# A change to a kernel

A Trainium2 kernel in Tile for eight cores. Each change is traced through the code before it is run; then its result is given, and at the end why.

## The inputs

From the reference program:

~~~python
D_MODEL = 1024
BATCH = 1
SEQ = 512
DEPTH = 1
HEAD_DIM = 64
N_Q_HEADS = D_MODEL // HEAD_DIM
N_KV_HEADS = N_Q_HEADS // 4
D_CONV = D_MODEL
CONV_WIDTH = 3
WINDOW = 128
BLOCK = 128
D_FF = ((8 * D_MODEL // 3 + 127) // 128) * 128
EPS = 1e-6
SPLITS = [D_CONV, D_CONV, D_CONV,
          N_Q_HEADS * HEAD_DIM, N_KV_HEADS * HEAD_DIM, N_KV_HEADS * HEAD_DIM,
          D_MODEL, D_MODEL]
D_IN = sum(SPLITS)
kernel_name = "hybrid_gated_conv_swa_encoder_block"
_drawn_inputs = setup_float32
def setup_float32(seed: int = 0) -> dict:
    key = jax.random.key(0)
    ks = jax.random.split(key, 16)
    nrm = jax.random.normal
    f32 = jnp.float32
    L, D = DEPTH, D_MODEL
    return {
        "x": nrm(ks[0], (BATCH, SEQ, D), f32),
        "c": nrm(ks[1], (BATCH, D), f32),
        "w_ada": nrm(ks[2], (L, D, 6 * D), f32) * (0.5 * D ** -0.5),
        "b_ada": nrm(ks[3], (L, 6 * D), f32) * 0.01,
        "norm1_gain": 1.0 + 0.02 * nrm(ks[4], (L, D), f32),
        "w_in": nrm(ks[5], (L, D, D_IN), f32) * D ** -0.5,
        "conv_w": nrm(ks[6], (L, CONV_WIDTH, D_CONV), f32) * CONV_WIDTH ** -0.5,
        "q_gain": 1.0 + 0.02 * nrm(ks[7], (L, HEAD_DIM), f32),
        "k_gain": 1.0 + 0.02 * nrm(ks[8], (L, HEAD_DIM), f32),
        "sink": 0.5 * nrm(ks[9], (L, N_Q_HEADS), f32),
        "w_o": nrm(ks[10], (L, D, D), f32) * D ** -0.5,
        "norm2_gain": 1.0 + 0.02 * nrm(ks[11], (L, D), f32),
        "w_up": nrm(ks[12], (L, D, 2 * D_FF), f32) * D ** -0.5,
        "ffn_conv_w": nrm(ks[13], (L, CONV_WIDTH, D_FF), f32) * CONV_WIDTH ** -0.5,
        "ffn_conv_b": 0.01 * nrm(ks[14], (L, D_FF), f32),
        "w_down": nrm(ks[15], (L, D_FF, D), f32) * D_FF ** -0.5,
    }
def setup_float32(seed=0):
    import zlib
    import numpy as np
    out = dict(_drawn_inputs(seed))
    spreads = {}
    factors = {'b_ada': 4.606,
     'norm1_gain': 7.692,
     'q_gain': 200.0,
     'k_gain': 200.0,
     'sink': 8.0,
     'norm2_gain': 64.0,
     'ffn_conv_b': 200.0}
    for name, (base, spread) in spreads.items():
        noise = np.random.default_rng([zlib.crc32(name.encode()), seed]).standard_normal(out[name].shape)
        drawn = base * np.exp(spread * noise) if base else spread * noise
        out[name] = __import__('jax').numpy.asarray(drawn.astype(out[name].dtype))
    for name, factor in factors.items():
        out[name] = (out[name] * factor).astype(out[name].dtype)
    return out
def setup_inputs():
    return {k: jnp.asarray(v).astype(jnp.bfloat16) for k, v in setup_float32(0).items()}
~~~

## The kernel

This version passes the check below.

~~~python
import numpy as np
import ml_dtypes
from concourse import mybir
import concourse.bass as bass
ALL = ("core_a", "core_b", "hbm")
def input_shard_spec():
    return {
        "conv_w": (None, None, ALL),
        "sink": (None, ALL),
        "ffn_conv_w": (None, None, ALL),
        "ffn_conv_b": (None, ALL),
    }
def kernel(tc, ins, outs):
    nc = tc.nc
    bf = mybir.dt.bfloat16
    f32 = mybir.dt.float32
    A = mybir.AluOpType
    F = mybir.ActivationFunctionType
    EPS = 1e-6
    G8 = [list(range(8))]
    x, w_ada, w_in = ins["x"][0], ins["w_ada"][0], ins["w_in"][0]
    w_o, w_up, w_down = ins["w_o"][0], ins["w_up"][0], ins["w_down"][0]
    out = outs[0][0]
    q = np.arange(128)[:, None]
    j = np.arange(384)[None, :]
    dist = np.abs(q + 128 - j)
    nd = np.where(dist <= 128, -dist.astype(np.float32), np.float32(-1e32))
    sel = np.zeros((128, 128), np.float32)
    sel[0:64, 0:64] = sel[0:64, 64:128] = np.eye(64)
    cst_d = nc.inline_tensor(np.concatenate([np.eye(128, dtype=np.float32), sel, nd], 1).astype(ml_dtypes.bfloat16), name="cst")
    slopes = (2.0 ** (-8.0 * np.arange(1, 17) / 16)).astype(np.float32).reshape(8, 2)
    half = np.repeat([[1.0, 0.0], [0.0, 1.0]], 4, axis=0).astype(np.float32)
    sl_d = nc.inline_tensor(np.concatenate([slopes, half], 1), name="slopes")
    def after(inst, dep):
        tc.add_manual_dep(inst.ins, dep.ins.name,
                          mybir.DependencyInfo(mybir.DependencyClass.Sync, mybir.DependencyReason.DATA),
                          reason="keep the DMA queues free for the exchange")
    with tc.sbuf_pool(name="sb", bufs=1) as P, tc.psum_pool(name="ps", bufs=1) as PS, \
            tc.sbuf_pool(name="wk", bufs=2) as W:
        def bank(tag, shape=(128, 512), dt=f32):
            return PS.tile(list(shape), dt, name=tag, tag=tag, bufs={"mm": 3, "sc": 2, "pT": 1, "oT": 1, "sm": 1}[tag])
        mod1 = P.tile([128, 8, 2], f32, name="mod1")
        mod2 = P.tile([128, 8, 4], f32, name="mod2")
        zr = P.tile([128, 8, 128], bf, name="zr")
        hp = [P.tile([128, 8, 128], bf, name=f"hp{i}") for i in range(4)]
        sqr = P.tile([128, 8, 128], bf, name="sqr")
        actr = [P.tile([128, 8, 128], bf, name=f"actr{i}") for i in range(3)]
        fing = [P.tile([128, 8, 256], bf, name=f"fing{i}") for i in range(2)]
        bufs = [mod1, mod2, zr, sqr] + hp + actr + fing
        with tc.collective(replica_groups=G8, sems=13, shared_outs=[b[:] for b in bufs]) as cc, \
                tc.manual_schedule():
            sem = iter(cc.sems)
            def send(dst, src, how, pattern):
                s = next(sem)
                inc = cc.remote_dma_broadcast_einops(dst[:], src, remote_sem=s, **{how: pattern})
                trig = cc.last_trigger
                cc.wait_inc(s, inc, acquire=[dst[:]])
                return trig
            ld = nc.sync.dma_start
            gd = nc.gpsimd.dma_start
            xt = [P.tile([128, 1024], bf, name=f"xt{t}", tag=f"xtam{t}") for t in range(4)]
            prA = P.tile([8, 128], bf, name="prA")
            prN = P.tile([16, 128], bf, name="prN")
            prQ = P.tile([8, 128], bf, name="prQ")
            prB = P.tile([32, 128], bf, name="prB")
            nc.vector.memset(prB[:], 0.0)
            cst = P.tile([128, 640], bf, name="cst_sb")
            ident, sel2, negd = cst[:, 0:128], cst[0:64, 128:256], cst[:, 256:640]
            wada1 = P.tile([128, 8, 256], bf, name="wada1")
            nc.scalar.preload_act_table_set("natural_log_exp_and_others")
            nc.scalar.dma_start(out=prA[0:8, :], in_=ins["c"][0].rearrange("(k p) -> k p", p=128))
            for t in range(2):
                ld(out=xt[t][:], in_=x[t * 128:(t + 1) * 128, :])
            nc.scalar.dma_start(out=cst[:, 0:256], in_=cst_d[:, 0:256])
            pid = nc.sync.partition_id()
            ld(out=prN[8:10, :], in_=ins["b_ada"][0, bass.ds(pid * 256, 256)].rearrange("(k p) -> k p", p=128))
            ld(out=wada1[:], in_=w_ada[:, bass.ds(pid * 256, 256)].rearrange("(k p) c -> p k c", p=128))
            nc.scalar.dma_start(out=prN[0:8, :], in_=ins["norm1_gain"][0].rearrange("(k p) -> k p", p=128))
            for t in range(2, 4):
                ld(out=xt[t][:], in_=x[t * 128:(t + 1) * 128, :])
            sinkb = P.tile([128, 2], bf, name="sinkb")
            slp = P.tile([128, 4], f32, name="slp")
            for i, nm in enumerate(("q_gain", "k_gain")):
                gd(out=prQ[i:i + 1, :].rearrange("p (h c) -> p h c", h=2), in_=ins[nm][0:1, :].unsqueeze(1).to_broadcast([1, 2, 64]))
            gd(out=prQ[2:5, :], in_=ins["conv_w"][0])
            gd(out=sinkb[:], in_=ins["sink"][0:1, :].to_broadcast([128, 2]))
            pidg = nc.gpsimd.partition_id()
            gd(out=prB[8:12, :], in_=ins["b_ada"][0, bass.ds(pidg * 512 + 2048, 512)].rearrange("(k p) -> k p", p=128))
            gd(out=prB[0:4, :], in_=ins["norm2_gain"][0, bass.ds((pidg // 4) * 512, 512)].rearrange("(k p) -> k p", p=128))
            gd(out=slp[:], in_=sl_d[bass.ds(pidg, 1), :].to_broadcast([128, 4]))
            for jj in range(3):
                n = 128 if jj < 2 else 96
                gd(out=prB[12 + 3 * jj:15 + 3 * jj, 0:n], in_=ins["ffn_conv_w"][0, :, 128 * jj:128 * jj + n])
            gd(out=prB[21:23, :], in_=ins["ffn_conv_b"][0, 0:256].rearrange("(k p) -> k p", p=128))
            gd(out=prB[23:24, 0:96], in_=ins["ffn_conv_b"][0:1, 256:352])
            SEC = {"q": 3072, "cc": 1024, "cu": 2048, "cb": 0, "ga": 4608, "gb": 5632}
            win = {}
            def load_win(nm):
                win[nm] = P.tile([128, 8, 128], bf, name="w_" + nm)
                return ld(out=win[nm][:], in_=w_in[:, bass.ds(pid * 128 + SEC[nm], 128)].rearrange("(k p) c -> p k c", p=128))
            load_win("q")
            ld(out=cst[:, 256:640], in_=cst_d[:, 256:640])
            eps = P.tile([128, 1], f32, name="eps")
            nc.vector.memset(eps[:], EPS)
            ones = P.tile([128, 512], bf, name="ones")
            nc.vector.memset(ones[:], 1.0)
            oblk = P.tile([128, 128], bf, name="oblk")
            nc.vector.memset(oblk[:], 0.0)
            nc.vector.memset(oblk[0:64, 0:64], 1.0)
            nc.vector.memset(oblk[64:128, 64:128], 1.0)
            wps = bank("sm")
            for _ in range(7):
                nc.tensor.matmul(wps[:], lhsT=ones[:, 0:128], rhs=ones[:], start=True, stop=True)
            xT = P.tile([128, 8, 512], bf, name="xT")
            ss = P.tile([128, 8], f32, name="ss")
            rs = P.tile([128, 4], f32, name="rs")
            def sq_act(t):
                sq = W.tile([128, 512], bf, name="sqa")
                nc.scalar.activation(sq[:], xt[t][:, 0:512], F.Square, accum_out=ss[:, 2 * t:2 * t + 1])
            def sq_dve(t):
                sq = W.tile([128, 512], bf, name="sqv")
                nc.vector.tensor_tensor_reduce(sq[:], xt[t][:, 512:1024], xt[t][:, 512:1024], 1.0, 0.0, A.mult, A.add, ss[:, 2 * t + 1:2 * t + 2])
            def rstd1(t):
                nc.vector.tensor_tensor(ss[:, 2 * t:2 * t + 1], ss[:, 2 * t:2 * t + 1], ss[:, 2 * t + 1:2 * t + 2], op=A.add)
                nc.scalar.activation(rs[:, t:t + 1], ss[:, 2 * t:2 * t + 1], F.Ln, scale=1.0 / 1024, bias=eps[:])
                nc.scalar.activation(rs[:, t:t + 1], rs[:, t:t + 1], F.Exp, scale=-0.5)
            def norm(t):
                xn = W.tile([128, 1024], bf, name="xn")
                nc.vector.tensor_scalar(xn[:], xt[t][:], rs[:, t:t + 1], None, op0=A.mult)
                tp = (bank("mm", (128, 4, 128), bf), bank(("pT", "oT")[t % 2], (128, 4, 128), bf))
                for k in range(8):
                    nc.tensor.transpose(tp[k // 4][:, k % 4, :], xn[:, k * 128:(k + 1) * 128], ident)
                return tp
            def evac(t, tp):
                nc.vector.tensor_copy(xT[:, 0:4, t * 128:(t + 1) * 128], tp[0][:])
                nc.scalar.copy(xT[:, 4:8, t * 128:(t + 1) * 128], tp[1][:])
            def warm(k):
                wps = bank("sm")
                for _ in range(k):
                    nc.tensor.matmul(wps[:], lhsT=ones[:, 0:128], rhs=ones[:], start=True, stop=True)
            def matvec(wt, n, bada, name, tag="sc"):
                ps = bank(tag)
                for jj in range(n):
                    for k in range(8):
                        nc.tensor.matmul(ps[:, jj:jj + 1], lhsT=wt[:, k, jj * 128:(jj + 1) * 128], rhs=cact[:, k:k + 1],
                                         start=(k == 0), stop=(k == 7))
                ms = P.tile([128, n], f32, name=name)
                return ms, nc.vector.tensor_tensor(ms[:], ps[:, 0:n], bada, op=A.add)
            prAT = P.tile([128, 18], f32, name="prAT")
            cact = P.tile([128, 8], bf, name="cact")
            pps = bank("sc", (128, 32), bf)
            nc.tensor.transpose(pps[:, 0:8], prA[:], cst[0:8, 0:8])
            pn = bank("sc", (128, 32), bf)
            nc.tensor.transpose(pn[:, 0:10], prN[0:10, :], cst[0:10, 0:10])
            sq_act(0)
            sq_dve(0)
            sq_act(1)
            rstd1(0)
            nc.vector.tensor_copy(prAT[:, 0:8], pps[:, 0:8])
            ce = P.tile([128, 8], f32, name="ce")
            nc.scalar.activation(ce[:], prAT[:, 0:8], F.Exp, scale=-1.0)
            sq_dve(1)
            nc.vector.tensor_copy(prAT[:, 8:18], pn[:, 0:10])
            nc.vector.tensor_scalar(ce[:], ce[:], 1.0, None, op0=A.add)
            nc.vector.reciprocal(ce[:], ce[:])
            nc.vector.tensor_tensor(cact[:], ce[:], prAT[:, 0:8], op=A.mult)
            rstd1(1)
            tp0 = norm(0)
            ms1, ms1_op = matvec(wada1, 2, prAT[:, 16:18], "ms1")
            t_mod1 = send(mod1, ms1[:], "repeat", "R p f -> S p R f")
            tp1 = norm(1)
            sq_dve(2)
            nc.scalar.copy(xT[:, 4:8, 0:128], tp0[1][:])
            sq_act(2)
            rstd1(2)
            nc.vector.tensor_copy(xT[:, 0:4, 0:128], tp0[0][:])
            sq_dve(3)
            sq_act(3)
            warm(3)
            tp2 = norm(2)
            rstd1(3)
            evac(1, tp1)
            warm(2)
            tp3 = norm(3)
            evac(2, tp2)
            warm(2)
            evac(3, tp3)
            kvo = (pid // 2) * 64
            wkv = P.tile([128, 8, 2, 64], bf, name="w_kv")
            for r in range(2):
                d = ld(out=wkv[:, :, r, :], in_=w_in[:, bass.ds(kvo + 4096 + 256 * r, 64)].rearrange("(k p) c -> p k c", p=128))
                after(d, ms1_op)
            for nm in ("gb", "cc", "cu", "ga", "cb"):
                load_win(nm)
            wada2 = P.tile([128, 8, 512], bf, name="wada2")
            ld(out=wada2[:], in_=w_ada[:, bass.ds(pid * 512 + 2048, 512)].rearrange("(k p) c -> p k c", p=128))
            half_c = (pid // 4) * 512
            xo = P.tile([128, 512], bf, name="xo")
            ld(out=xo[:], in_=x[bass.ds((pid % 4) * 128, 128), bass.ds(half_c, 512)])
            wo = P.tile([128, 8, 512], bf, name="wo")
            for i in range(2):
                ld(out=wo[:, 4 * i:4 * i + 4, :], in_=w_o[i * 512:(i + 1) * 512, bass.ds(half_c, 512)].rearrange("(k p) c -> p k c", p=128))
            wua = P.tile([128, 8, 352], bf, name="wua")
            wug = P.tile([128, 8, 352], bf, name="wug")
            for wt, o in ((wua, 0), (wug, 2816)):
                for i in range(2):
                    ld(out=wt[:, 4 * i:4 * i + 4, :], in_=w_up[i * 512:(i + 1) * 512, bass.ds(pid * 352 + o, 352)].rearrange("(k p) c -> p k c", p=128))
            wd = [P.tile([128, 8, 512], bf, name=f"wd{i}") for i in range(3)]
            wdv = w_down.rearrange("(r f) c -> f r c", r=8)
            chunks = []
            for jj in range(3):
                n = 128 if jj < 2 else 96
                for r in range(0, 8, 2):
                    d = ld(out=wd[jj][:n, r:r + 2, :], in_=wdv[jj * 128:jj * 128 + n, r:r + 2, bass.ds(half_c, 512)])
                    if len(chunks) > 2:
                        after(d, chunks[-3])
                    chunks.append(d)
            m1 = mod1[:].rearrange("p r j -> p (r j)")
            a1 = P.tile([128, 8], f32, name="a1")
            nc.vector.scalar_tensor_tensor(a1[:], m1[:, 8:16], 1.0, prAT[:, 8:16], op0=A.add, op1=A.mult)
            hT = xT
            for k in range(8):
                if k in (2, 5):
                    nc.scalar.activation(hT[:, k, :], xT[:, k, :], F.Identity, scale=a1[:, k:k + 1], bias=m1[:, k:k + 1])
                else:
                    nc.vector.tensor_scalar(hT[:, k, :], xT[:, k, :], a1[:, k:k + 1], m1[:, k:k + 1], op0=A.mult, op1=A.add)
            def proj_mm(ps, lhs, ks=range(8)):
                for k in ks:
                    nc.tensor.matmul(ps[:], lhsT=lhs(k), rhs=hT[:, k, :], start=(k == 0), stop=(k == 7))
            def wl(nm):
                return lambda k: win[nm][:, k, :]
            ppq = bank("pT", (128, 32), bf)
            nc.tensor.transpose(ppq[:, 0:5], prQ[0:5, :], cst[0:5, 0:5])
            prQT = P.tile([128, 5], f32, name="prQT")
            nc.vector.tensor_copy(prQT[:], ppq[:, 0:5])
            cwf = prQT[:, 2:5]
            qkg = P.tile([128, 1], f32, name="qkg")
            nc.vector.scalar_tensor_tensor(qkg[:], prQT[:, 0:1], 0.125, prQT[:, 1:2], op0=A.mult, op1=A.mult)
            nsink = P.tile([128, 2], f32, name="nsink")
            nc.vector.tensor_scalar(nsink[:], sinkb[:], -1.0, None, op0=A.mult)
            bias = P.tile([128, 2, 384], f32, name="bias")
            for h in range(2):
                nc.vector.tensor_scalar(bias[:, h, :], negd, slp[:, h:h + 1], None, op0=A.mult)
            sbs = {}
            for n in range(3):
                w = 384 if n else 256
                sbs[n] = P.tile([128, 2, 385], f32, name=f"sbs{n}")
                nc.gpsimd.tensor_copy(sbs[n][:, :, w], nsink[:])
            sbs[3] = sbs[0]
            qps = bank("mm")
            proj_mm(qps, wl("q"))
            sqq = W.tile([128, 512], bf, name="sqt")
            nc.scalar.activation(sqq[:], qps[:], F.Square)
            kps = bank("mm")
            kvl = lambda k: wkv[:, k, :, :]
            proj_mm(kps, kvl, range(0, 3))
            qss = bank("sc")
            nc.tensor.matmul(qss[:], lhsT=oblk[:], rhs=sqq[:], start=True, stop=True)
            proj_mm(kps, kvl, range(3, 8))
            def rstd(pss):
                r = W.tile([128, 512], f32, name="rqk")
                nc.scalar.activation(r[:], pss[:], F.Ln, scale=1.0 / 64, bias=eps[:])
                nc.scalar.activation(r[:], r[:], F.Exp, scale=-0.5)
                return r
            rq = rstd(qss)
            sqk = W.tile([128, 512], bf, name="sqt")
            nc.scalar.activation(sqk[0:64, :], kps[0:64, :], F.Square)
            kvs = P.tile([128, 512], bf, name="kvs")
            nc.vector.tensor_copy(kvs[:], kps[:])
            qn = P.tile([128, 512], bf, name="qn")
            nc.vector.scalar_tensor_tensor(qn[:], qps[:], qkg[:], rq[:], op0=A.mult, op1=A.mult)
            gbp = bank("mm")
            proj_mm(gbp, wl("gb"), range(0, 2))
            kss = bank("sc")
            nc.tensor.matmul(kss[:], lhsT=ones[0:64, 0:128], rhs=sqk[0:64, :], start=True, stop=True)
            proj_mm(gbp, wl("gb"), range(2, 4))
            kd = bank("sc")
            nc.tensor.matmul(kd[:], lhsT=sel2, rhs=kvs[0:64, :], start=True, stop=True)
            vps = bank("pT", (128, 4, 64), bf)
            for t in range(4):
                nc.tensor.transpose(vps[:, t, :], kvs[64:128, t * 128:(t + 1) * 128], cst[64:128, 64:128])
            proj_mm(gbp, wl("gb"), range(4, 8))
            rk = rstd(kss)
            nc.scalar.preload_act_table(F.Tanh)
            vt = P.tile([128, 4, 64], bf, name="vt")
            nc.vector.tensor_copy(vt[:], vps[:])
            kn = P.tile([128, 512], bf, name="kn")
            nc.vector.tensor_tensor(kn[:], kd[:], rk[:], op=A.mult)
            st = {}
            def scores(n):
                k0, k1 = max(0, n - 1), min(3, n + 1)
                nk = k1 - k0 + 1
                w = nk * 128
                off = (k0 - (n - 1)) * 128
                m = W.tile([128, 2], f32, name="m")
                den = W.tile([128, 2], f32, name="den")
                p = W.tile([128, 2, 386], bf, name="p")
                for h in range(2):
                    sc = bank("sc")
                    nc.tensor.matmul(sc[:, 0:w], lhsT=qn[64 * h:64 * h + 64, n * 128:(n + 1) * 128],
                                     rhs=kn[64 * h:64 * h + 64, k0 * 128:k0 * 128 + w], start=True, stop=True)
                    nc.vector.tensor_tensor_reduce(sbs[n][:, h, 0:w], sc[:, 0:w], bias[:, h, off:off + w], -1.0,
                                                   nsink[:, h:h + 1], A.add, A.min, m[:, h:h + 1])
                st[n] = (k0, nk, p, den, m)
            def exps(n):
                k0, nk, p, den, m = st[n]
                w = nk * 128
                for h in range(2):
                    nc.scalar.activation(p[:, h, 0:w + 1], sbs[n][:, h, 0:w + 1], F.Exp, scale=-1.0, bias=m[:, h:h + 1], accum_out=den[:, h:h + 1])
            def pscale(n):
                k0, nk, p, den, m = st[n]
                nc.vector.reciprocal(den[:], den[:])
                for h in range(2):
                    nc.vector.tensor_scalar(p[:, h, 0:nk * 128], p[:, h, 0:nk * 128], den[:, h:h + 1], None, op0=A.mult)
            def ptrans(n):
                k0, nk, p, den, m = st[n]
                pT = bank("pT", (128, 2, 3, 128), bf)
                pTs = W.tile([128, 2, 3, 128], bf, name="pTs")
                for h in range(2):
                    for kb in range(nk):
                        nc.tensor.transpose(pT[:, h, kb, :], p[:, h, kb * 128:(kb + 1) * 128], ident)
                st[n] = (k0, nk, pTs, pT)
            def pcopy(n):
                k0, nk, pTs, pT = st[n]
                nc.scalar.copy(pTs[:, :, 0:nk, :], pT[:, :, 0:nk, :])
            z = P.tile([128, 2, 512], bf, name="z")
            z1 = P.tile([128, 512], f32, name="z1")
            z2 = P.tile([128, 512], f32, name="z2")
            tb = P.tile([128, 512], f32, name="tb")
            def pv(n):
                k0, nk, pTs, _ = st[n]
                oT = bank("oT", (128, 128))
                for h in range(2):
                    for kb in range(nk):
                        nc.tensor.matmul(oT[64 * h:64 * h + 64, :], lhsT=vt[:, k0 + kb, :],
                                         rhs=pTs[:, h, kb, :], start=(kb == 0), stop=(kb == nk - 1))
                st[n] = oT
            def gate(n):
                sl = slice(n * 128, (n + 1) * 128)
                nc.vector.scalar_tensor_tensor(z2[:, sl], tb[:, sl], 1.0, st[n][:], op0=A.add, op1=A.mult)
            nc.scalar.activation(tb[:], gbp[:], F.Tanh, scale=0.5)
            ccp, cup, gap, cbp = bank("mm"), None, None, None
            proj_mm(ccp, wl("cc"), range(0, 2))
            ppb = bank("sm", (128, 32), bf)
            nc.tensor.transpose(ppb[:, 0:24], prB[0:24, :], cst[0:24, 0:24])
            scores(0)
            exps(0)
            prBT = P.tile([128, 24], f32, name="prBT")
            nc.vector.tensor_copy(prBT[:], ppb[:, 0:24])
            g2n = prBT[:, 0:4]
            fcw = lambda n, tap, jj: prBT[0:n, 12 + 3 * jj + tap:13 + 3 * jj + tap]
            fcb = lambda n, jj: prBT[0:n, 21 + jj:22 + jj]
            proj_mm(ccp, wl("cc"), range(2, 6))
            scores(1)
            exps(1)
            proj_mm(ccp, wl("cc"), range(6, 8))
            pscale(0)
            cup = bank("mm")
            proj_mm(cup, wl("cu"), range(0, 3))
            scores(2)
            ptrans(0)
            pcopy(0)
            exps(2)
            ccs = P.tile([128, 512], f32, name="ccs")
            nc.scalar.copy(ccs[:], ccp[:])
            proj_mm(cup, wl("cu"), range(3, 6))
            pscale(1)
            pv(0)
            scores(3)
            proj_mm(cup, wl("cu"), range(6, 8))
            ptrans(1)
            pcopy(1)
            exps(3)
            gate(0)
            pscale(2)
            ms2, _ = matvec(wada2, 4, prBT[:, 8:12], "ms2", "sm")
            t_m2 = send(mod2, ms2[:], "repeat", "R p f -> S p R f")
            xop = bank("sm", (128, 4, 128), bf)
            for k in range(4):
                nc.tensor.transpose(xop[:, k, :], xo[:, k * 128:(k + 1) * 128], ident)
            xoT = P.tile([128, 4, 128], f32, name="xoT", tag="w_q")
            nc.scalar.copy(xoT[:], xop[:])
            gap = bank("mm")
            proj_mm(gap, wl("ga"), range(0, 3))
            pv(1)
            ptrans(2)
            u = P.tile([128, 512], f32, name="u")
            nc.vector.tensor_tensor(u[:], cup[:], ccs[:], op=A.mult)
            cv = P.tile([128, 512], f32, name="cv")
            nc.scalar.activation(cv[:], u[:], F.Copy, scale=cwf[:, 1:2])
            pcopy(2)
            gate(1)
            pscale(3)
            proj_mm(gap, wl("ga"), range(3, 8))
            pv(2)
            ptrans(3)
            nc.vector.scalar_tensor_tensor(cv[:, 1:512], u[:, 0:511], cwf[:, 0:1], cv[:, 1:512], op0=A.mult, op1=A.add)
            nc.vector.scalar_tensor_tensor(cv[:, 0:511], u[:, 1:512], cwf[:, 2:3], cv[:, 0:511], op0=A.mult, op1=A.add)
            gate(2)
            ta = P.tile([128, 512], f32, name="ta")
            nc.scalar.activation(ta[:], gap[:], F.Tanh, scale=0.5)
            pcopy(3)
            wv_ = P.tile([128, 512], f32, name="wv_", tag="ccs")
            nc.vector.scalar_tensor_tensor(wv_[:], ta[:], 1.0, cv[:], op0=A.add, op1=A.mult)
            cbs = []
            for i in range(2):
                cbp = bank("mm", (128, 256))
                for k in range(8):
                    nc.tensor.matmul(cbp[:], lhsT=win["cb"][:, k, :], rhs=hT[:, k, i * 256:i * 256 + 256], start=(k == 0), stop=(k == 7))
                    if i == 0 and k == 3:
                        pv(3)
                        gate(3)
                cbs.append(cbp)
            warm(4)
            m2 = mod2[:].rearrange("p r j -> p (r j)")
            sh2 = P.tile([128, 8], bf, name="sh2")
            nc.vector.tensor_copy(sh2[:], m2[:, 8:16])
            m2h = m2.rearrange("p (s h b) -> p s h b", s=4, h=2)
            mo = P.tile([128, 4, 4], f32, name="mo")
            nc.vector.tensor_scalar(mo[:], m2h[:, :, 0, :], slp[:, 2:3], None, op0=A.mult)
            nc.vector.scalar_tensor_tensor(mo[:], m2h[:, :, 1, :], slp[:, 3:4], mo[:], op0=A.mult, op1=A.add)
            g1h = P.tile([128, 4], f32, name="g1h")
            nc.vector.tensor_scalar(g1h[:], mo[:, 0, :], 0.5, None, op0=A.mult)
            a2 = P.tile([128, 4], f32, name="a2")
            nc.vector.scalar_tensor_tensor(a2[:], mo[:, 2, :], 1.0, g2n, op0=A.add, op1=A.mult)
            g1a = P.tile([128, 4], f32, name="g1a")
            nc.vector.tensor_tensor(g1a[:], g1h[:], a2[:], op=A.mult)
            xoa = P.tile([128, 4, 128], f32, name="xoa", tag="w_kv")
            nc.gpsimd.tensor_tensor(xoa[:], xoT[:], a2[:].unsqueeze(2).to_broadcast([128, 4, 128]), op=A.mult)
            for i in range(2):
                sl = slice(i * 256, i * 256 + 256)
                nc.vector.tensor_tensor(z1[:, sl], cbs[i][:], wv_[:, sl], op=A.mult)
                nc.vector.tensor_tensor(z[:, 0, sl], z1[:, sl], z2[:, sl], op=A.add)
                nc.scalar.copy(z[:, 1, sl], z[:, 0, sl])
            t_z = send(zr, z[:].rearrange("p d (g t) -> p (d g) t", g=4), "rearrange", "R p S t -> S p R t")
            nc.scalar.preload_act_table_set("natural_log_exp_and_others")
            NB = [128, 128, 96]
            shp = bank("sm")
            for gi, wt in ((0, wua), (1, wug)):
                for jj in range(3):
                    n = NB[jj]
                    for k in range(8):
                        nc.tensor.matmul(shp[0:n, gi * 3 + jj:gi * 3 + jj + 1], lhsT=wt[:, k, jj * 128:jj * 128 + n], rhs=sh2[:, k:k + 1],
                                         start=(k == 0), stop=(k == 7))
            x1 = P.tile([128, 4, 128], f32, name="x1", tag="w_gb")
            sq1 = P.tile([128, 4, 128], f32, name="sq1")
            sqb = P.tile([128, 128], bf, name="sqb")
            yps = []
            for b in range(4):
                yp = bank(("mm", "mm", "mm", "pT")[b], (128, 128))
                for r in range(8):
                    nc.tensor.matmul(yp[:], lhsT=wo[:, r, b * 128:(b + 1) * 128], rhs=zr[:, r, :], start=(r == 0), stop=(r == 7))
                hs = P.tile([128, 128], bf, name=f"hs{b}")
                nc.vector.scalar_tensor_tensor(hs[:], yp[:], g1a[:, b:b + 1], xoa[:, b, :], op0=A.mult, op1=A.add)
                send(hp[b], hs[:], "repeat", "R p t -> S p R t")
                nc.vector.scalar_tensor_tensor(x1[:, b, :], yp[:], g1h[:, b:b + 1], xoT[:, b, :], op0=A.mult, op1=A.add)
                nc.scalar.activation(sq1[:, b, :], x1[:, b, :], F.Square)
            nc.vector.tensor_tensor(sq1[:, 0, :], sq1[:, 0, :], sq1[:, 1, :], op=A.add)
            nc.vector.tensor_tensor(sq1[:, 0, :], sq1[:, 0, :], sq1[:, 2, :], op=A.add)
            nc.vector.tensor_tensor(sqb[:], sq1[:, 0, :], sq1[:, 3, :], op=A.add)
            send(sqr, sqb[:], "repeat", "R p t -> S p R t")
            shb = P.tile([128, 6], f32, name="shb")
            for c0, c1, n in ((0, 2, 128), (2, 3, 96), (3, 5, 128), (5, 6, 96)):
                nc.vector.tensor_copy(shb[0:n, c0:c1], shp[0:n, c0:c1])
            bt = P.tile([128, 3], f32, name="bt")
            am = [P.tile([128, 514], f32, name=f"am{jj}", tag=f"xtam{jj}") for jj in range(3)]
            for jj in range(3):
                n = NB[jj]
                nc.vector.tensor_tensor(bt[0:n, jj:jj + 1], fcw(n, 0, jj), fcw(n, 1, jj), op=A.add)
                nc.vector.tensor_tensor(bt[0:n, jj:jj + 1], bt[0:n, jj:jj + 1], fcw(n, 2, jj), op=A.add)
                nc.vector.tensor_tensor(bt[0:n, jj:jj + 1], bt[0:n, jj:jj + 1], shb[0:n, jj:jj + 1], op=A.mult)
                nc.vector.tensor_tensor(bt[0:n, jj:jj + 1], bt[0:n, jj:jj + 1], fcb(n, jj), op=A.add)
                nc.vector.tensor_scalar(am[jj][0:n, 0:1], shb[0:n, jj:jj + 1], -1.0, None, op0=A.mult)
                nc.vector.tensor_scalar(am[jj][0:n, 513:514], shb[0:n, jj:jj + 1], -1.0, None, op0=A.mult)
            NB = [128, 128, 96]
            KS = (0, 4, 1, 5, 2, 6, 3, 7)
            def up_mm(ps, wt, jj, ks):
                n = NB[jj]
                for k in ks:
                    nc.tensor.matmul(ps[0:n, :], lhsT=wt[:, k, jj * 128:jj * 128 + n], rhs=hp[k % 4][:, 4 * (k // 4):4 * (k // 4) + 4, :],
                                     start=(k == KS[0]), stop=(k == KS[-1]))
            r2f = P.tile([128, 512], f32, name="r2f")
            gl, at = {}, {}
            def a_mul(ps, jj):
                n = NB[jj]
                nc.vector.tensor_tensor(am[jj][0:n, 1:513], ps[0:n, :], r2f[0:n, :], op=A.mult)
            ats, t2s = {}, {}
            def a_tap(jj, dve=False):
                n = NB[jj]
                ats[jj] = P.tile([128, 512], f32, name=f"at{jj}", tag=("z1", "z2", "ta")[jj])
                t2s[jj] = P.tile([128, 512], f32, name=f"t2{jj}", tag=("w_cc", "w_cu", "w_ga")[jj])
                nc.scalar.activation(ats[jj][0:n, :], am[jj][0:n, 1:513], F.Identity, scale=fcw(n, 1, jj), bias=bt[0:n, jj:jj + 1])
                if dve:
                    nc.vector.scalar_tensor_tensor(ats[jj][0:n, :], am[jj][0:n, 2:514], fcw(n, 2, jj), ats[jj][0:n, :], op0=A.mult, op1=A.add)
                    return
                nc.scalar.activation(t2s[jj][0:n, :], am[jj][0:n, 2:514], F.Copy, scale=fcw(n, 2, jj))
                nc.gpsimd.tensor_tensor(ats[jj][0:n, :], ats[jj][0:n, :], t2s[jj][0:n, :], op=A.add)
            def a_gelu(jj):
                n = NB[jj]
                nc.vector.scalar_tensor_tensor(ats[jj][0:n, :], am[jj][0:n, 0:512], fcw(n, 0, jj), ats[jj][0:n, :], op0=A.mult, op1=A.add)
                gl[jj] = P.tile([128, 512], f32, name=f"gl{jj}", tag=("u", "cv", "tb")[jj])
                nc.scalar.activation(gl[jj][0:n, :], ats[jj][0:n, :], F.Gelu_apprx_tanh)
            act = [P.tile([128, 2, 512], bf, name=f"act{i}") for i in range(3)]
            nc.gpsimd.memset(act[2][96:128, :, :], 0.0)
            def g_post(ps, jj):
                n = NB[jj]
                gm = W.tile([128, 512], f32, name="gm", tag="rqk")
                nc.vector.tensor_tensor(gm[0:n, :], ps[0:n, :], r2f[0:n, :], op=A.mult)
                for i in range(2):
                    sl = slice(i * 256, i * 256 + 256)
                    nc.vector.scalar_tensor_tensor(act[jj][0:n, 0, sl], gm[0:n, sl], shb[0:n, 3 + jj:4 + jj], gl[jj][0:n, sl], op0=A.add, op1=A.mult)
                    nc.scalar.copy(act[jj][0:n, 1, sl], act[jj][0:n, 0, sl])
                return send(actr[jj], act[jj][:].rearrange("p d (g t) -> p (d g) t", g=4), "rearrange", "R p S t -> S p R t")
            ap = [bank("mm") for _ in range(3)]
            for i in range(4):
                for jj in range(3):
                    up_mm(ap[jj], wua, jj, KS[2 * i:2 * i + 2])
            g0, g1 = bank("sc"), bank("sc")
            up_mm(g0, wug, 0, KS[0:2])
            ssp = bank("oT")
            for i in range(2):
                nc.tensor.matmul(ssp[:], lhsT=ones[:, 0:128], rhs=sqr[:, 4 * i:4 * i + 4, :], start=(i == 0), stop=(i == 1))
            nc.scalar.activation(r2f[:], ssp[:], F.Ln, scale=1.0 / 1024, bias=eps[:])
            nc.scalar.activation(r2f[:], r2f[:], F.Exp, scale=-0.5)
            nc.scalar.preload_act_table(F.Gelu_apprx_tanh)
            up_mm(g0, wug, 0, KS[2:8])
            up_mm(g1, wug, 1, KS)
            a_mul(ap[0], 0)
            a_mul(ap[1], 1)
            a_mul(ap[2], 2)
            a_tap(0, True)
            a_tap(1)
            a_gelu(0)
            g_post(g0, 0)
            a_tap(2)
            a_gelu(1)
            g_post(g1, 1)
            a_gelu(2)
            g2p = bank("mm")
            up_mm(g2p, wug, 2, KS)
            g_post(g2p, 2)
            def down(tag, jj, ps=None, bs=range(4)):
                ps = bank(tag, (128, 4, 128)) if ps is None else ps
                n = NB[jj]
                for b in bs:
                    for r in range(8):
                        nc.tensor.matmul(ps[:, b, :], lhsT=wd[jj][0:n, r, b * 128:(b + 1) * 128], rhs=actr[jj][0:n, r, :],
                                         start=(r == 0), stop=(r == 7))
                return ps
            def down_add(ps, dst, bs=range(4)):
                for b in bs:
                    nc.vector.scalar_tensor_tensor(dst[:, b, :], ps[:, b, :], mo[:, 3, b:b + 1], x1[:, b, :], op0=A.mult, op1=A.add)
            x2 = P.tile([128, 4, 128], bf, name="x2")
            def finish(ps, i):
                down_add(ps, x2, (2 * i, 2 * i + 1))
                fp = bank("pT", (128, 2, 128), bf)
                for b in range(2):
                    nc.tensor.transpose(fp[:, b, :], x2[:, 2 * i + b, :], ident)
                fin = P.tile([128, 256], bf, name=f"fin{i}")
                nc.vector.tensor_copy(fin[:], fp[:].rearrange("p i c -> p (i c)"))
                send(fing[i], fin[:], "repeat", "R p f -> S p R f")
                for d in range(2):
                    c0 = d * 512 + i * 256
                    ld(out=out[:, c0:c0 + 256].rearrange("(g t) c -> t g c", g=4), in_=fing[i][:, 4 * d:4 * d + 4, :])
            for jj in range(2):
                down_add(down("mm", jj), x1)
            e0 = down("sc", 2, bs=(0, 1))
            e1 = down("sm", 2, bs=(2, 3))
            finish(e0, 0)
            finish(e1, 1)
~~~

## The check

Each version is built for the chip and then run in the instruction-level simulator with its race detector on. The run must end, and the outputs must be finite and agree with the reference within bounds. A version can fail by a data race, a semaphore race, a deadlock, NaN or inf, wrong values, a read of memory that it has not written, or a refusal by the build. The simulator fills memory that was never written with NaN and refuses most reads of bytes that still belong to an earlier tile. Tile gives a tile its slot at its first write; tiles of one tag take their slots in the order in which the code first writes them, while other ready work may be reordered; a deadlock over slots is found when the kernel is built.

## Change 1, to the kernel above

~~~diff
--- before.py
+++ after.py
@@ -120,19 +120,23 @@
             def sq_dve(t):
                 sq = W.tile([128, 512], bf, name="sqv")
                 nc.vector.tensor_tensor_reduce(sq[:], xt[t][:, 512:1024], xt[t][:, 512:1024], 1.0, 0.0, A.mult, A.add, ss[:, 2 * t + 1:2 * t + 2])
+            def ssum(t):
+                nc.vector.tensor_tensor(ss[:, 2 * t:2 * t + 1], ss[:, 2 * t:2 * t + 1], ss[:, 2 * t + 1:2 * t + 2], op=A.add)
             def rstd1(t):
-                nc.vector.tensor_tensor(ss[:, 2 * t:2 * t + 1], ss[:, 2 * t:2 * t + 1], ss[:, 2 * t + 1:2 * t + 2], op=A.add)
                 nc.scalar.activation(rs[:, t:t + 1], ss[:, 2 * t:2 * t + 1], F.Ln, scale=1.0 / 1024, bias=eps[:])
                 nc.scalar.activation(rs[:, t:t + 1], rs[:, t:t + 1], F.Exp, scale=-0.5)
-            def norm(t):
+            def xnorm(t):
                 xn = W.tile([128, 1024], bf, name="xn")
                 nc.vector.tensor_scalar(xn[:], xt[t][:], rs[:, t:t + 1], None, op0=A.mult)
+                return xn
+            def xtrans(t, xn):
                 tp = (bank("mm", (128, 4, 128), bf), bank(("pT", "oT")[t % 2], (128, 4, 128), bf))
                 for k in range(8):
                     nc.tensor.transpose(tp[k // 4][:, k % 4, :], xn[:, k * 128:(k + 1) * 128], ident)
                 return tp
-            def evac(t, tp):
+            def evac_v(t, tp):
                 nc.vector.tensor_copy(xT[:, 0:4, t * 128:(t + 1) * 128], tp[0][:])
+            def evac_s(t, tp):
                 nc.scalar.copy(xT[:, 4:8, t * 128:(t + 1) * 128], tp[1][:])
             def warm(k):
                 wps = bank("sm")
@@ -155,6 +159,7 @@
             sq_act(0)
             sq_dve(0)
             sq_act(1)
+            ssum(0)
             rstd1(0)
             nc.vector.tensor_copy(prAT[:, 0:8], pps[:, 0:8])
             ce = P.tile([128, 8], f32, name="ce")
@@ -164,27 +169,34 @@
             nc.vector.tensor_scalar(ce[:], ce[:], 1.0, None, op0=A.add)
             nc.vector.reciprocal(ce[:], ce[:])
             nc.vector.tensor_tensor(cact[:], ce[:], prAT[:, 0:8], op=A.mult)
+            ssum(1)
             rstd1(1)
-            tp0 = norm(0)
+            tp0 = xtrans(0, xnorm(0))
+            xn1 = xnorm(1)
+            sq_dve(2)
             ms1, ms1_op = matvec(wada1, 2, prAT[:, 16:18], "ms1")
             t_mod1 = send(mod1, ms1[:], "repeat", "R p f -> S p R f")
-            tp1 = norm(1)
-            sq_dve(2)
-            nc.scalar.copy(xT[:, 4:8, 0:128], tp0[1][:])
+            tp1 = xtrans(1, xn1)
+            evac_s(0, tp0)
             sq_act(2)
+            ssum(2)
             rstd1(2)
-            nc.vector.tensor_copy(xT[:, 0:4, 0:128], tp0[0][:])
+            evac_v(0, tp0)
+            sq_act(3)
             sq_dve(3)
-            sq_act(3)
             warm(3)
-            tp2 = norm(2)
+            tp2 = xtrans(2, xnorm(2))
+            ssum(3)
             rstd1(3)
-            evac(1, tp1)
+            evac_s(1, tp1)
+            evac_v(1, tp1)
+            warm(1)
+            tp3 = xtrans(3, xnorm(3))
+            evac_v(2, tp2)
+            evac_s(2, tp2)
             warm(2)
-            tp3 = norm(3)
-            evac(2, tp2)
-            warm(2)
-            evac(3, tp3)
+            evac_v(3, tp3)
+            evac_s(3, tp3)
             kvo = (pid // 2) * 64
             wkv = P.tile([128, 8, 2, 64], bf, name="w_kv")
             for r in range(2):
@@ -220,7 +232,7 @@
             nc.vector.scalar_tensor_tensor(a1[:], m1[:, 8:16], 1.0, prAT[:, 8:16], op0=A.add, op1=A.mult)
             hT = xT
             for k in range(8):
-                if k in (2, 5):
+                if k in (6, 7):
                     nc.scalar.activation(hT[:, k, :], xT[:, k, :], F.Identity, scale=a1[:, k:k + 1], bias=m1[:, k:k + 1])
                 else:
                     nc.vector.tensor_scalar(hT[:, k, :], xT[:, k, :], a1[:, k:k + 1], m1[:, k:k + 1], op0=A.mult, op1=A.add)
@@ -442,6 +454,7 @@
                     for k in range(8):
                         nc.tensor.matmul(shp[0:n, gi * 3 + jj:gi * 3 + jj + 1], lhsT=wt[:, k, jj * 128:jj * 128 + n], rhs=sh2[:, k:k + 1],
                                          start=(k == 0), stop=(k == 7))
+            warm(4)
             x1 = P.tile([128, 4, 128], f32, name="x1", tag="w_gb")
             sq1 = P.tile([128, 4, 128], f32, name="sq1")
             sqb = P.tile([128, 128], bf, name="sqb")
@@ -455,15 +468,18 @@
                 send(hp[b], hs[:], "repeat", "R p t -> S p R t")
                 nc.vector.scalar_tensor_tensor(x1[:, b, :], yp[:], g1h[:, b:b + 1], xoT[:, b, :], op0=A.mult, op1=A.add)
                 nc.scalar.activation(sq1[:, b, :], x1[:, b, :], F.Square)
-            nc.vector.tensor_tensor(sq1[:, 0, :], sq1[:, 0, :], sq1[:, 1, :], op=A.add)
-            nc.vector.tensor_tensor(sq1[:, 0, :], sq1[:, 0, :], sq1[:, 2, :], op=A.add)
+                if b > 1:
+                    nc.vector.tensor_tensor(sq1[:, 0, :], sq1[:, 0, :], sq1[:, b - 1, :], op=A.add)
             nc.vector.tensor_tensor(sqb[:], sq1[:, 0, :], sq1[:, 3, :], op=A.add)
             send(sqr, sqb[:], "repeat", "R p t -> S p R t")
             shb = P.tile([128, 6], f32, name="shb")
             for c0, c1, n in ((0, 2, 128), (2, 3, 96), (3, 5, 128), (5, 6, 96)):
                 nc.vector.tensor_copy(shb[0:n, c0:c1], shp[0:n, c0:c1])
             bt = P.tile([128, 3], f32, name="bt")
-            am = [P.tile([128, 514], f32, name=f"am{jj}", tag=f"xtam{jj}") for jj in range(3)]
+            am = [P.tile([128, 514], f32 if jj else bf, name=f"am{jj}", tag=f"xtam{jj}") for jj in range(3)]
+            dg = P.tile([128, 3, 128], bf, name="dg")
+            for tap in range(3):
+                nc.gpsimd.tensor_scalar(dg[:, tap, :], ident, fcw(128, tap, 0), None, op0=A.mult)
             for jj in range(3):
                 n = NB[jj]
                 nc.vector.tensor_tensor(bt[0:n, jj:jj + 1], fcw(n, 0, jj), fcw(n, 1, jj), op=A.add)
@@ -515,24 +531,28 @@
             for i in range(4):
                 for jj in range(3):
                     up_mm(ap[jj], wua, jj, KS[2 * i:2 * i + 2])
+                if i == 2:
+                    ssp = bank("oT")
+                    for d in range(2):
+                        nc.tensor.matmul(ssp[:], lhsT=ones[:, 0:128], rhs=sqr[:, 4 * d:4 * d + 4, :], start=(d == 0), stop=(d == 1))
+                    nc.scalar.activation(r2f[:], ssp[:], F.Ln, scale=1.0 / 1024, bias=eps[:])
+                    nc.scalar.activation(r2f[:], r2f[:], F.Exp, scale=-0.5)
+                    nc.scalar.preload_act_table(F.Gelu_apprx_tanh)
             g0, g1 = bank("sc"), bank("sc")
-            up_mm(g0, wug, 0, KS[0:2])
-            ssp = bank("oT")
-            for i in range(2):
-                nc.tensor.matmul(ssp[:], lhsT=ones[:, 0:128], rhs=sqr[:, 4 * i:4 * i + 4, :], start=(i == 0), stop=(i == 1))
-            nc.scalar.activation(r2f[:], ssp[:], F.Ln, scale=1.0 / 1024, bias=eps[:])
-            nc.scalar.activation(r2f[:], r2f[:], F.Exp, scale=-0.5)
-            nc.scalar.preload_act_table(F.Gelu_apprx_tanh)
-            up_mm(g0, wug, 0, KS[2:8])
-            up_mm(g1, wug, 1, KS)
+            up_mm(g0, wug, 0, KS)
             a_mul(ap[0], 0)
             a_mul(ap[1], 1)
             a_mul(ap[2], 2)
-            a_tap(0, True)
             a_tap(1)
-            a_gelu(0)
+            up_mm(g1, wug, 1, KS[0:4])
+            cps = bank("oT")
+            for tap in range(3):
+                nc.tensor.matmul(cps[:], lhsT=dg[:, tap, :], rhs=am[0][:, tap:tap + 512], start=(tap == 0), stop=(tap == 2))
+            gl[0] = P.tile([128, 512], f32, name="gl0", tag="u")
+            nc.scalar.activation(gl[0][:], cps[:], F.Gelu_apprx_tanh, bias=bt[:, 0:1])
+            up_mm(g1, wug, 1, KS[4:8])
+            a_tap(2)
             g_post(g0, 0)
-            a_tap(2)
             a_gelu(1)
             g_post(g1, 1)
             a_gelu(2)
~~~

### Trace

1. The diff by hunk.
 - Hunk 1 splits `rstd1` into `ssum` plus `rstd1`, `norm` into `xnorm` plus `xtrans`, and `evac` into `evac_v` plus `evac_s` (tags `xn`, `mm`, `pT`, `oT`).
 - Hunks 2 and 3 reorder the calls over the four token tiles and change `warm(2)` to `warm(1)` before tile 3.
 - Hunk 4 moves the ACT share of the `hT` loop from k = 2, 5 to k = 6, 7.
 - Hunk 5 adds `warm(4)` after the `shp` matmuls (tag `sm`).
 - Hunk 6 moves the `sq1` additions into the `b` loop, makes `am[0]` bf16 and adds `dg`, [128,3,128] bf16.
 - Hunk 7 moves `ssp` (tag `oT`) inside the `ap` loop, replaces the taps of block 0 by three matmuls into `cps` (tag `oT`), and allocates `gl[0]` under tag `u`.

2. Split of the norms. Does each `rstd1(t)` still follow its sum? `ssum(0); rstd1(0)`, then `ssum(1)`, `ssum(2)` and `ssum(3)` each stand before the matching `rstd1`. `ssum(2)` reads columns 4 and 5, written by `sq_act(2)` and the earlier `sq_dve(2)`. `ssum(3)` follows `sq_act(3)` and `sq_dve(3)`. Every sum has both writers ahead of it.

3. Slots in the norm phase. `xn` has two buffers: `xn0` and `xn1` are taken, and `xn2` needs the transposes of tile 0, which `xtrans(0, xnorm(0))` issued long before. `mm` has three banks: tiles 0, 1 and 2 fill them, and tile 3 needs `evac_v(0, tp0)`, which stands before it. `pT` for tile 2 needs `evac_s(0, tp0)`, also before it. `oT` for tile 3 needs `evac_s(1, tp1)`, which the new order places before `xtrans(3, ...)`. `warm` on `sm` has no reader to wait for. No cycle arises here even with every queue in written order.

4. `hT` loop. Each k in 0..7 is written once, with the same formula on ACT or DVE: `scale=a1`, `bias=m1`. The in-place write reads the same `xT[:, k, :]`. Only the engine changes.

5. Running sum of squares. For b = 2 the line adds `sq1[:, 1]` into `sq1[:, 0]`; for b = 3 it adds `sq1[:, 2]`; the later line adds `sq1[:, 3]` into `sqb`. All four terms appear once, and each square is issued on ACT in an earlier trip, so DVE has no later instruction to wait for.

6. Block 0 convolution as matmuls. With `dg[k, tap, m] = ident[k, m] * fcw[k]`, the product gives row m the value fcw[m] · am[m, tap + i]. Taps 0, 1, 2 read columns 0:512, 1:513, 2:514, the same neighbours as the removed `am[..., 0:512]`, `1:513` and `2:514`. Column 0 and column 513 are written by `tensor_scalar(am[jj][0:n, 0:1], ...)` and its twin, and 1:513 by `a_mul(ap[0], 0)`, all before the first matmul. The bias `bt[:, 0:1]` replaces the Identity bias. Both matmul operands are bf16, and one output row is 512 fp32 columns, exactly one bank. GpSimd reads only SBUF (`ident`, `prBT`), which respects its lack of a PSUM port. `am[0]` in bf16 costs a rounding of the order that `hp` and `actr` already take. Values agree.

7. `oT` in hunk 7. `ssp` is read by the Ln activation, and `cps` is first written after that activation in the code. ACT needs only `sqr` for it, which was sent after the four `hp` sends, none of which depends on the `up_mm` calls. The wait on `sqr` ahead of `hp[3]`'s matmuls delays PE but forms no circle. `g1` (an `sc` bank) and `cps` are open at once but lie in different banks, so one group's `first_mm` cannot clear the other's bits. `gl[0]` under `u` comes after `u`'s last read by the `cv` lines. `g_post(g0, 0)` waits for `gl[0]`, which waits for `cps` and `a_mul(ap[0], 0)`, earlier on DVE.

8. `warm(4)` in hunk 5. What holds the `sm` bank at that point? `bank` gives `"sm": 1`, one buffer. The holder is `shp = bank("sm")`, filled by the 48 matmuls just before. Its readers are `nc.vector.tensor_copy(shb[0:n, c0:c1], shp[0:n, c0:c1])`, printed after the whole `b` loop and after `send(sqr, ...)`. The new call runs `wps = bank("sm")` and writes it with a matmul, so that first write must wait until `shp` is released, that is, until those four copies are done.

9. Can the copies run before the warm matmuls? On DVE, in written order, the first trip has `nc.vector.scalar_tensor_tensor(hs[:], yp[:], ...)` for b = 0. It reads `yp`, filled by PE matmuls placed after `warm(4)`. The chain is: the first warm matmul waits for the `shb` copies; the copies stand behind `hs0`..`hs3`, the `x1` updates and the `sq1` additions on DVE; `hs0` waits for `yp` of b = 0; those matmuls stand behind `warm(4)` on PE. The Trainium skill states that MATMULs start and complete in program order and that the VectorE queue is strict FIFO, so neither engine skips the block at run time. The circle closes.

10. Could build-time ordering break it? The code is inside `tc.manual_schedule()`, which points to the written order being kept. If ready work were still allowed past a blocked instruction, the `yp` matmuls could be placed before `warm(4)`, the copies would then run, and the circle would vanish. The printed lines do not define that call beyond its name. The other `sm` uses fit a written order: `ppb` is copied before `ms2`'s matvec, `xop` before the earlier `warm(4)`, and `shp` before `e1`. Only the new call takes the bank ahead of its previous tile's readers.

11. Weighing. The norm reorder, the running sum, `dg` and the moved `ssp` all close. The remaining fault is the single `sm` buffer: it is met before any `yp` matmul, on every run that keeps the written order. The forecast is a deadlock over that slot, found by the build, with the remaining doubt lying in whether the scheduler may move the `yp` work ahead.

Verdict before the run: it deadlocks (chance of passing: 17 in 100).

### Result

The version deadlocked.

~~~text
concourse.bass_interp.DeadlockException: Deadlock detected!
Tile sm_736 (needed by I-737, InstMatmult from kernel.py::144) is waiting for a slot of tag 'sm' (without tag= or offset=, a tile's tag is its name) of pool 'ps' (bufs=1); all of that tag's slots are held by sm_687.
If the tiles on a line above must be live at the same time, raise bufs= for their tag or give some of them another tag.
Core 0, ins I-738, InstMatmult from kernel.py::144 deadlocked waiting for instruction I-737, InstMatmult from kernel.py::144 to start in instruction I-738
Core 0, ins I-739, InstMatmult from kernel.py::144 deadlocked waiting for instruction I-738, InstMatmult from kernel.py::144 to start in instruction I-739
Core 0, ins I-745, InstMatmult from kernel.py::465 deadlocked waiting for instruction I-740, InstMatmult from kernel.py::144 to start in instruction I-745
Core 0, ins I-746, InstMatmult from kernel.py::465 deadlocked waiting for instruction I-745, InstMatmult from kernel.py::465 to start in instruction I-746
Core 0, ins I-747, InstMatmult from kernel.py::465 deadlocked waiting for instruction I-746, InstMatmult from kernel.py::465 to start in instruction I-747
Core 0, ins I-751, InstMatmult from kernel.py::465 deadlocked waiting for instruction I-750, InstMatmult from kernels/tile_own_a
~~~

## Trying a fix

Steps 8 and 9 found it: sm_736, needed by I-737, is the added warm(4)'s tile, and sm_687, holding the slot, is shp. I-745 at line 465, a yp matmul, waits for I-740, the last warm matmul. The shb copies must stand before warm(4).

~~~diff
--- before.py
+++ after.py
@@ -455,4 +455,7 @@
                         nc.tensor.matmul(shp[0:n, gi * 3 + jj:gi * 3 + jj + 1], lhsT=wt[:, k, jj * 128:jj * 128 + n], rhs=sh2[:, k:k + 1],
                                          start=(k == 0), stop=(k == 7))
+            shb = P.tile([128, 6], f32, name="shb")
+            for c0, c1, n in ((0, 2, 128), (2, 3, 96), (3, 5, 128), (5, 6, 96)):
+                nc.vector.tensor_copy(shb[0:n, c0:c1], shp[0:n, c0:c1])
             warm(4)
             x1 = P.tile([128, 4, 128], f32, name="x1", tag="w_gb")
@@ -473,7 +476,4 @@
             nc.vector.tensor_tensor(sqb[:], sq1[:, 0, :], sq1[:, 3, :], op=A.add)
             send(sqr, sqb[:], "repeat", "R p t -> S p R t")
-            shb = P.tile([128, 6], f32, name="shb")
-            for c0, c1, n in ((0, 2, 128), (2, 3, 96), (3, 5, 128), (5, 6, 96)):
-                nc.vector.tensor_copy(shb[0:n, c0:c1], shp[0:n, c0:c1])
             bt = P.tile([128, 3], f32, name="bt")
             am = [P.tile([128, 514], f32 if jj else bf, name=f"am{jj}", tag=f"xtam{jj}") for jj in range(3)]
~~~

The four copies need only the 48 shp matmuls, which precede warm(4) on PE, so DVE frees the sm bank without any yp. The hs updates already stood behind those matmuls through PE order, so no new circle arises, and no tile or byte is added. What remains is a later fault hidden by the build's stop, such as the bf16 am[0] against the bounds or the slots of cps and ssp; both appear sound. Chance of passing: 88 in 100.

The patched version passed the check.

The run confirms that the circle over the `sm` bank is gone and that nothing it hid fails the check; the patched version was not run on a chip. The patch cures the fault and keeps every part of the change. It gives up a little freedom: the warm matmuls now wait for the four `shb` copies. Calling `warm(4)` before `shp = bank("sm")` would also avoid the circle by the code, but no run tested that.

## Why change 1 failed

By the message, a tile waits for a slot of its tag until the holder releases it, and `bank` gives `"sm": 1`. Before the change no tile of tag `sm` was written between the `shp` matmuls and the `shb` copies. The next one was `e1`, whose matmuls are written long after those copies, so the late copies did no harm.

On a chip. The build stops while the instructions are being ordered, so no program exists and nothing reaches a chip.

The trace in hindsight. Steps 8 and 9 decided it, and both hold: one `sm` slot, `shp` unread, and the `yp` matmuls queued behind the warm ones.

Step 10 left open whether the `yp` work could move ahead of the blocked matmul, judging `tc.manual_schedule()` by its name alone; the result settles that it did not. The patched version keeps the norm reorder, the running sum, `dg` and the moved `ssp`, so its pass agrees with what steps 2 to 7 concluded, though no run tested those hunks one by one.

To carry over. When a call that writes a new tile of a tag with one slot is inserted inside `tc.manual_schedule()`, find the tile whose slot it must take, and check that every use of that tile can finish without any work queued behind the new call, whether it waits for that work directly or stands behind such a wait in another engine's queue.
